# A change to a kernel

A Trainium2 kernel in raw Bass. Each change is traced through the code before it is run; then its result is given, and at the end why.

## The inputs

From the reference program:

~~~python
D_MODEL = 1024
BATCH = 1
SEQ = 512
DEPTH = 1
DEC_BATCH = 8
DEC_SEQ = 4
PAST_LEN = 4096
PAGE_SIZE = 128
HEAD_DIM = 64
Q_BLOCK = 128
NSA_HEADS = 8
NSA_KV_GROUPS = 2
NSA_HPG = NSA_HEADS // NSA_KV_GROUPS
CMP_LEN = 32
CMP_STRIDE = 16
CMP_HIDDEN = 2 * HEAD_DIM
SLC_LEN = 64
SLC_TOPN = 16
SLC_Q_BLOCK = 64
NSA_WIN = 512
FORCE_BONUS = 1.0e4
RWKV_HEADS = 8
RWKV_W = RWKV_HEADS * HEAD_DIM
R_DECAY = 64
R_ICLR = 64
R_GATE = 128
SHIFT_W = 3 * RWKV_W + R_DECAY + R_ICLR + R_GATE
GN_EPS = 64e-5
DIL_CONFIGS = ((128, 1), (512, 4), (2048, 16))
DIL_HPG = 4
DIL_HEADS = DIL_HPG * len(DIL_CONFIGS)
DIL_W = DIL_HEADS * HEAD_DIM
FF_HIDDEN = -(-8 * D_MODEL // (3 * 256)) * 256
NSA_Q = NSA_HEADS * HEAD_DIM
NSA_KV = 2 * NSA_KV_GROUPS * HEAD_DIM
NSA_GATE = 3 * NSA_HEADS
IN_SPLITS = (NSA_Q, NSA_KV, NSA_KV, NSA_KV, NSA_GATE, SHIFT_W, DIL_W, DIL_W, DIL_W, 3 * D_MODEL)
IN_W = sum(IN_SPLITS)
DEEPNORM_ALPHA = (2 * DEPTH) ** 0.25
DEEPNORM_BETA = (8 * DEPTH) ** -0.25
~~~

The reference program's inputs, by name, type and shape:

~~~text
x_prompt: float32 [1, 512, 1024]
x_sample: float32 [8, 4, 1024]
cache_nsa_cmp: float32 [1, 320, 2, 2, 128, 64]
cache_nsa_slc: float32 [1, 320, 2, 2, 128, 64]
cache_nsa_win: float32 [1, 8, 2, 2, 512, 64]
state_rwkv: float32 [1, 8, 8, 64, 64]
state_rwkv_shift: float32 [1, 8, 1, 1792]
cache_dil0: float32 [1, 8, 2, 4, 128, 64]
cache_dil1: float32 [1, 8, 2, 4, 512, 64]
cache_dil2: float32 [1, 8, 2, 4, 2048, 64]
page_table: int32 [8, 32]
c_prompt: float32 [1, 1024]
c_sample: float32 [8, 1024]
w_ada: float32 [1, 1024, 6144]
b_ada: float32 [1, 6144]
w_in: float32 [1, 1024, 8472]
phi_w1: float32 [1, 2, 32, 64, 128]
phi_pe: float32 [1, 2, 32, 64]
phi_w2: float32 [1, 2, 128, 64]
rw_mu: float32 [1, 1792]
rw_w0: float32 [1, 512]
rw_w2: float32 [1, 64, 512]
rw_a0: float32 [1, 512]
rw_a2: float32 [1, 64, 512]
rw_g2: float32 [1, 128, 512]
rw_kk: float32 [1, 512]
rw_ka: float32 [1, 512]
rw_rk: float32 [1, 8, 64]
rw_gn_g: float32 [1, 512]
rw_gn_b: float32 [1, 512]
w_br_a: float32 [1, 512, 1024]
w_br_b: float32 [1, 512, 1024]
w_br_c: float32 [1, 256, 1024]
w_o: float32 [1, 1024, 1024]
ln1_g: float32 [1, 1024]
ln1_b: float32 [1, 1024]
ln2_g: float32 [1, 1024]
ln2_b: float32 [1, 1024]
w_ffn1: float32 [1, 1024, 5632]
w_ffn2: float32 [1, 2816, 1024]
~~~

## The kernel

This version passes the check below. Parts that the changes do not touch are left out, as marked.

~~~python
import math
from contextlib import ExitStack
import numpy as np
import concourse.bass as bass
from concourse import mybir
P = 128
D = 1024
KD = D // P
SEQ = 512
DB, DT = 8, 4
NS = DB * DT
NT = SEQ + NS
HN = NT // 2
HD = 64
# ... lines 15 to 41 left out
TILE0 = {}
TILES = {}
GROUPS = []
_t = 0
for _n, _c, _w in SEGMENTS:
    TILE0[_n], TILES[_n] = _t, -(-_w // P)
# ... lines 48 to 67 left out
        self.eng, self.sem, self.n = eng, sem, 0
# ... lines 69 to 84 left out
def ps_maker(nc, ctx, phase):
    return lambda name, shape: ctx.enter_context(nc.psum_tensor(f"{phase}_{name}", shape, F32))
def conditioning(nc, a, m):
    with ExitStack() as ctx:
        sem, sb, ps = (f(nc, ctx, "ada") for f in (sem_maker, sb_maker, ps_maker))
# ... lines 90 to 101 left out
        loaded, xloaded, ploaded = sem("loaded"), sem("xloaded"), sem("ploaded")
        w_in = [sem(f"w{i}") for i in range(KD)]
        silu = sem("silu")
        xps, xev, cps, cev, mps, mev = (sem(s) for s in ("xps", "xev", "cps", "cev", "mps", "mev"))
        vch, modulated, high = sem("vch"), sem("modulated"), sem("high")
        with nc.Block() as block:
            @block.sync
            def _(sp):
                sp.dma_start(c9[0:1, :], a["c_prompt"]).then_inc(loaded, 16)
                sp.dma_start(c9[1:1 + DB, :], a["c_sample"]).then_inc(loaded, 16)
                sp.dma_start(m["ident"][:, :], a["c_ident"]).then_inc(loaded, 16)
                for k in range(KD):
                    sp.dma_start(wada[:, k, :], a["w_ada"][0, k * P:(k + 1) * P, 0:ADA_W]).then_inc(w_in[k], 16)
# ... lines 115 to 117 left out
                for name, rows in PROWS:
                    v = a[name][0]
                    if name == "rw_rk":
                        v = v.rearrange("h d -> (h d)")
# ... lines 122 to 127 stand in the diff
                nc.scalar.activation(c9[:, :], c9[:, :], ACT.Silu).then_inc(silu, 1)
                act.wait_ge(modulated, 1)
                for k in range(KD):
                    nc.scalar.activation(m["hh"][:, k], hT[:, k], ACT.Copy).then_inc(high, 1)
            @block.tensor
            def _(pe):
# ... lines 134 to 137 left out
                def turn(k):
# ... lines 139 to 142 left out
                    i.then_inc(xps, 1)
                for k in range(KD):
# ... lines 145 to 154 left out
                    pe.wait_ge(w_in[k], 16)
# ... lines 156 to 162 left out
            def _(dve):
# ... lines 164 to 169 left out
                for k in range(KD):
                    dve.wait_ge(xps, k + 1)
# ... lines 172 to 182 left out
                for k in range(KD):
                    dve.wait_ge(high, k + 1)
                    split_low(dve, m["hl"][:, k], hT[:, k], m["hh"][:, k]).then_inc(vch, 1)
# ... lines 186 to 212 left out
def split_low(eng, lo, x, hi):
    return eng.tensor_tensor(lo, x, hi.bitcast(F32), ALU.subtract)
# ... lines 215 to 232 left out
class Projection:
    NW = 3
    ORDER = ("pb", "kvc", "kvs", "kvw", "kc", "vc", "ga", "qa", "qc", "gm")
    UNSTORED = ("kvc", "vc")
    def __init__(self, nc, a, m, ctx):
        sem, sb, ps = (f(nc, ctx, "inp") for f in (sem_maker, sb_maker, ps_maker))
        self.nc, self.a, self.m = nc, a, m
        groups = [g for n in self.ORDER for g in GROUPS if TILE0[n] <= g[2] < TILE0[n] + TILES[n]]
        self.tiles = [(c + j * P, t0 + j, min(P, w - j * P)) for c, w, t0 in groups for j in range(-(-w // P))]
        of = lambda name: [n for n, x in enumerate(self.tiles) if 0 <= x[1] - TILE0[name] < TILES[name]]
        self.shift, self.gates = of("pb"), of("ga")
# ... lines 244 to 246 left out
        self.w = sb("w", [P, self.NW, KD, P])
        self.wh, self.wl = sb("wh", [P, 2, KD, P], F32R), sb("wl", [P, 2, KD, P], F32R)
        self.o = sb("o", [P, 3, NT])
        self.tok = sb("tok", [P, 2, 5, P])
        self.pbs = sb("pbs", [NS + 1, 2, P])
# ... lines 252 to 258 stand in the diff
        self.tstored = [sem(f"ts{i}") for i in range(2)]
        self.sstored = [sem(f"ss{i}") for i in range(2)]
        self.gstored = sem("gs")
        self.ch = sem("ch")
    def at(self, n, k=0.0):
        return n - 14 if n < 14 else (n - 14 + k / KD) * PACE
    def stores_before(self, n):
        return len([i for i in self.stored_tiles if i < n and i % 3 == n % 3])
    def turn_mark(self, n):
        return sum(2 if i in self.token or i in self.gates else 1 for i in self.turns if i < n)
    def sync(self, sp):
        a = self.a
        w_r = a["w_in"][0].rearrange("(k p) n -> p k n", p=P)
        def load(n):
            c, t, rows = self.tiles[n]
# ... lines 274 to 282 stand in the diff
                load(n + self.NW)
            yield self.at(n, KD + 1)
# ... lines 285 to 297 left out
        elif n in self.gates:
# ... lines 299 to 313 left out
    def tensor(self, pe):
        ident, acc, o = self.m["ident"], self.acc, self.o
# ... lines 316 to 332 left out
        for n, (c, t, rows) in enumerate(self.tiles):
            for k in range(KD):
                h, pair = k % 2, 2 * (k // 2)
                yield self.at(n, k)
                if k == 0:
                    pe.wait_ge(self.low, n + 1)
# ... lines 339 to 353 left out
    def scalar(self, act):
        nc, m = self.nc, self.m
        def cast(n):
            rows = self.tiles[n][2]
            act.wait_ge(self.loaded[n % self.NW], 16 * (n // self.NW + 1))
            if n >= 2:
                act.wait_ge(self.done, 2 * (n - 1))
            nc.scalar.activation(self.wh[:, n % 2, :, 0:rows], self.w[:, n % self.NW, :, 0:rows], ACT.Copy).then_inc(self.high, 1)
        def keep_prompt(n):
            act.wait_ge(self.turned, self.turn_mark(n) + 1)
            if n in self.token:
                i = self.token.index(n)
                if i >= 2:
                    act.wait_ge(self.tstored[i % 2], 32 * (i // 2))
                x = nc.scalar.activation(self.tok[:, i % 2, 0:4, :], self.tb[:, :].rearrange("p (t c) -> p t c", t=4), ACT.Copy)
            elif n in self.gates:
                x = nc.scalar.activation(m["gateP"][:, :, :], self.tb[:, :].rearrange("p (t c) -> p t c", t=4)[:, :, 0:24], ACT.Sigmoid)
            else:
# ... lines 372 to 374 left out
                x = nc.scalar.activation(self.pbs[:, f % 2, :], self.tb[0:NS + 1, 0:P], ACT.Copy)
            x.then_inc(self.kept, 1)
        def keep_sample(n):
            act.wait_ge(self.turned, self.turn_mark(n) + 2)
            if n in self.token:
                i = self.token.index(n)
                nc.scalar.activation(self.tok[0:NS, i % 2, 4, :], self.tb[0:NS, 0:P], ACT.Copy).then_inc(self.kept, 1)
# ... lines 382 to 388 left out
        for n, (c, t, rows) in enumerate(self.tiles):
# ... lines 390 to 401 left out
            for h in range(2):
                act.wait_ge(self.done, 2 * n + 1 + h)
                nc.scalar.activation(self.o[0:rows, n % 3, h * HN:(h + 1) * HN], self.acc[0:rows, h, 0:HN], ACT.Copy).then_inc(self.evac, 1)
    def vector(self, dve):
        for n, (c, t, rows) in enumerate(self.tiles):
            yield self.at(n - 1, 2.5) if n else self.at(0) - 0.9
            dve.wait_ge(self.high, n + 1)
            split_low(dve, self.wl[:, n % 2, :, 0:rows], self.w[:, n % self.NW, :, 0:rows], self.wh[:, n % 2, :, 0:rows]).then_inc(self.low, 1)
def new_prompt_rows(sp, a, out):
    TM = a["TM"]
    for name, col in (("cmp", 0), ("slc", 256), ("win", 512)):
        sp.dma_start(a[f"o_{name}_p"][0, 0].rearrange("v g t d -> t (v g) d"),
# ... lines 414 to 422 left out
        rows = TM[SEQ + b * DT:SEQ + (b + 1) * DT]
# ... lines 424 to 436 left out
    for name, w, heads, rows, cut in (("dil2", 2048, 8, 1, 28), ("dil1", 512, 8, 4, 4), ("win", 512, 4, 4, 4), ("dil0", 128, 8, 16, 1)):
        src = a["cache_nsa_win" if name == "win" else f"cache_{name}"][0].rearrange("b v h t d -> (b v h) (t d)")
        dst = a[f"o_{name}_s"][0].rearrange("b v h t d -> (b v h) (t d)")
# ... lines 440 to 446 left out
    for i, (dst, src) in enumerate(pieces):
# ... lines 448 to 462 left out
PROLOGUE = 17
PACE = 2.5
def start_of(t):
    return PROLOGUE + ITER * t
# ... lines 467 to 473 left out
class Mixer:
    def __init__(self, nc, a, m, ctx, proj):
        sem, sb, ps = (f(nc, ctx, "rw") for f in (sem_maker, sb_maker, ps_maker))
# ... lines 477 to 503 left out
        self.B, self.C, self.D = ps("B", [P, 2, 512]), ps("C", [P, 2, 512]), ps("D", [P, 512])
# ... lines 505 to 509 left out
        self.bonused, self.bsum, self.cumd, self.exps, self.final, self.turned, self.tkept = (
            sem(n) for n in ("bonused", "bsum", "cumd", "exps", "final", "turned", "tkept"))
# ... lines 512 to 518 left out
    at = staticmethod(lambda h: (slice((h % 2) * 64, (h % 2) * 64 + 64), h // 2))
# ... lines 520 to 661 left out
    def prepare_vector(self, dve):
# ... lines 663 to 671 left out
        for e in range(5):
# ... lines 673 to 741 left out
            dve.wait_ge(self.exps, 3 * e + 1)
# ... lines 743 to 753 left out
        pos, at = self.pos, self.at
# ... lines 755 to 801 left out
    def chunk_scalar(self, act):
        for t in range(4):
            yield start_of(t) + 8.4
            act.wait_ge(self.akd, t + 1)
            self.nc.scalar.activation(self.akv[:, t % 2, :], self.B[:, 0], ACT.Copy).then_inc(self.akk, 1)
            for l in range(1, NL):
                yield start_of(t) + 9.4 + (l - 1) * 1.8
                act.wait_ge(self.lvx, t * (NL - 1) + l)
                self.nc.scalar.activation(self.X, self.blocks(self.B[:, 0]), ACT.Copy).then_inc(self.xk, 1)
    def chunk_vector(self, dve):
# ... lines 812 to 814 left out
        mask = lambda n: masks[:, n:n + 1, :].to_broadcast([P, 8, CH])
        mask4 = lambda n: masks[:, n:n + 1, :].unsqueeze(1).to_broadcast([P, 2, 4, CH])
        split = lambda x: x.rearrange("p (a f) c -> p a f c", a=2)
        p = self.B[:, :, 0:4 * CH].rearrange("p a (f c) -> p a f c", c=CH)
# ... lines 819 to 825 stand in the diff
                        dve.wait_ge(self.lvy, (NL - 1) * t)
                    c_(dve.tensor_copy(split(lt), p))
# ... lines 828 to 838 left out
            for l in range(1, NL):
                lv = t * (NL - 1) + l
                if l + 1 < NL:
# ... lines 842 to 848 stand in the diff
                    c_.n += 1
                dve.tensor_tensor(TT, TT, self.blocks(self.B[:, 0]), ALU.subtract).then_inc(self.lvk, 1)
    def c_at(self, c, j):
        return start_of(c // 2 + 1) + 0.3 + ((c % 2) * 6 + j) * 1.4
    def state_tensor(self, pe):
        pos, at, C, S = self.pos, self.at, self.C, self.S
# ... lines 855 to 905 left out
    def state_scalar(self, act):
        c = Chain(act, self.sach)
        nc, C = self.nc, self.C
        for n in range(NCH):
# ... lines 910 to 914 left out
            nc.scalar.activation(self.U[cb, :], C[cb, 0], ACT.Copy, scale=-1.0).then_inc(self.uk, 1)
            act.wait_ge(self.osp, n + 1)
            nc.scalar.activation(self.m["obT"][:, :, n * CH:(n + 1) * CH], C[:, 1, 0:4 * CH].rearrange("p (f c) -> p f c", f=4),
                                 ACT.Copy).then_inc(self.ok, 1)
# ... lines 919 to 923 left out
    def state_vector(self, dve):
        C, S = self.C, self.S
# ... lines 926 to 928 left out
        for c in range(NCH):
# ... lines 930 to 934 left out
            dve.tensor_tensor(hp(self.X1[cb, :]), C[cb, :, 0:4 * CH], hp(self.akv[cb, t % 2, :]), ALU.add).then_inc(self.x1k, 1)
# ... lines 936 to 938 left out
            dve.tensor_tensor(S[:, :, :], S[:, :, :], self.gam[:, t % 2, :, c % 2:c % 2 + 1].to_broadcast([P, 4, HD]), ALU.mult).then_inc(self.sk, 1)
# ... lines 940 to 942 left out
            dve.tensor_tensor(oc, oc, f4(C[:, 1]), ALU.add).then_inc(self.oadd, 1)
# ... lines 944 to 949 left out
    def early_sync(self, sp):
        a, m = self.a, self.m
        yield -15
        sp.dma_start(m["pages"][:, :], a["page_lanes"]).then_inc(m["pages_in"], 16)
        sp.dma_start(m["lane"][:, :], a["c_lane"]).then_inc(m["pages_in"], 16)
# ... lines 955 to 957 left out
        sp.dma_start(m["first_w1"][:, :, :], w1[:, 0]).then_inc(m["w1_in"], 16)
        sp.dma_start(m["first_pe"][:, :], a["phi_pe"][0].rearrange("v l d -> (v l d)").rearrange("(c p) -> c p", p=P)).then_inc(m["w1_in"], 16)
    def early_vector(self, dve):
        m, pt = self.m, self.m["pages"]
        ch = Chain(dve, m["pages_done"])
        yield start_of(5) - 2
        dve.wait_ge(m["pages_in"], 32)
        ch(dve.tensor_scalar(pt[:, :], pt[:, :], 32.0, None, ALU.mult))
        ch(dve.tensor_tensor(pt[:, :], pt[:, :], m["lane"][:, 0:1].to_broadcast([P, 2 * DB]), ALU.add))
        for c in range(4):
            dve.tensor_scalar(m["pageidx"][:, c, :], pt[:, :], float(8 * c), None, ALU.add).then_inc(m["pages_ready"], 1)
    def early_pool(self, pool):
        yield start_of(5) + 19
        self.retired(pool)
        pool.wait_ge(self.m["pages_ready"], 4)
        for w in range(3):
            gather_pages(pool, self.a, self.m["pageidx"], self.m["first_pages"][:, (w + 2) % 4], self.m[f"got{w}"], 0, w)
    def norm_tensor(self, pe):
        m, D, ones = self.m, self.D, self.m["headones"]
        for i, e in enumerate(self.ORDER):
            w, cols = self.width(e), self.cols(e)
            o = m["obT"][:, :, cols]
            if e == 0:
                yield start_of(5) + 15
                pe.wait_ge(self.sample.back, 16)
# ... lines 983 to 1044 left out
class SampleRecurrence:
    HR = HD // 2
    HH = HR // 2
    def __init__(self, nc, a, m, ot, sem, sb):
# ... lines 1049 to 1056 left out
        self.loaded, self.ch, self.done, self.back = (sem(s) for s in ("sloaded", "sch", "sdone", "sback"))
    def load(self, sp):
        st, HR = self.a["state_rwkv"][0].rearrange("b h i j -> (b h) i j"), self.HR
        for ih in range(2):
            sp.dma_start(self.S[ih * 64:ih * 64 + 64], st[:, ih * HR:(ih + 1) * HR, :]).then_inc(self.loaded, 16)
            for b in range(DB):
                p0 = ih * 64 + b * 8
                rows = self.a["DQ"][b * DT:(b + 1) * DT]
                for t in range(DT):
                    sp.dma_start(self.q[t][p0:p0 + 8], rows[t, 0:5].rearrange("q (h d) -> h q d", h=8)).then_inc(self.loaded, 16)
                sp.dma_start(self.vs[p0:p0 + 8], rows[:, 5, :].rearrange("t (h d) -> h t d", h=8)[:, :, ih * HR:(ih + 1) * HR]).then_inc(self.loaded, 16)
    def vector(self, dve, start, pace):
        B = [P, self.HH, HD]
        over_i = lambda x: x.unsqueeze(1).to_broadcast(B)
        over_j = lambda x: x.unsqueeze(2).to_broadcast(B)
        c = Chain(dve, self.ch)
        for t in range(DT):
            r, d, k, kk, b = (self.q[t][:, j, :] for j in range(5))
            for i in range(2):
                at = start + pace * (2 * t + i)
                half = slice(i * self.HH, (i + 1) * self.HH)
                S, sa, v, o, tmp = self.S[:, half, :], self.sa[:, half], self.vs[:, t, half], self.o[:, t, half], self.tmp
                yield at
                if t == 0 and i == 0:
                    dve.wait_ge(self.loaded, 16 * (2 + 2 * DB * (DT + 1)))
                c(dve.tensor_tensor(tmp, S, over_i(kk), ALU.mult))
                yield at + 0.1 * pace
                c(dve.tensor_reduce(sa, tmp, AX, ALU.add))
                yield at + 0.2 * pace
                c(dve.tensor_tensor(S, S, over_i(d), ALU.mult))
                yield at + 0.3 * pace
                c(dve.tensor_tensor(tmp, over_j(sa), over_i(b), ALU.mult))
                yield at + 0.4 * pace
                c(dve.tensor_tensor(S, S, tmp, ALU.subtract))
                yield at + 0.5 * pace
                c(dve.tensor_tensor(tmp, over_j(v), over_i(k), ALU.mult))
                yield at + 0.6 * pace
                c(dve.tensor_tensor(S, S, tmp, ALU.add))
                yield at + 0.7 * pace
                c(dve.tensor_tensor(tmp, S, over_i(r), ALU.mult))
                yield at + 0.8 * pace
                c(dve.tensor_reduce(o, tmp, AX, ALU.add))
        dve.sem_inc(self.done, 1)
# ... lines 1100 to 1110 left out
def project_and_mix(nc, a, m):
    with ExitStack() as ctx:
        sem, sb = (f(nc, ctx, "rws") for f in (sem_maker, sb_maker))
        proj = Projection(nc, a, m, ctx)
        mix = Mixer(nc, a, m, ctx, proj)
        mix.sample = SampleRecurrence(nc, a, m, mix.ot, sem, sb)
        with nc.Block() as block:
            @block.sync
            def _(sp):
                weave(proj.sync(sp), mix.sync(sp), mix.early_sync(sp))
# ... lines 1121 to 1123 left out
            def _(pe):
                weave(proj.tensor(pe), mix.prepare_tensor(pe), mix.chunk_tensor(pe), mix.state_tensor(pe), mix.norm_tensor(pe))
            @block.scalar
            def _(act):
                weave(proj.scalar(act), mix.prepare_scalar(act), mix.chunk_scalar(act), mix.state_scalar(act), mix.norm_scalar(act))
# ... lines 1129 to 1135 stand in the diff
class Compression:
    NSEQ = DB
# ... lines 1138 to 1140 left out
        sem, sb, ps = (f(nc, ctx, "cmp") for f in (sem_maker, sb_maker, ps_maker))
# ... lines 1142 to 1144 left out
        self.rows = lambda h: P if h < 2 else SEQ // 16
# ... lines 1146 to 1174 left out
    def sync(self, sp):
# ... lines 1176 to 1178 left out
        sp.dma_start(self.w2[:, :, :], a["phi_w2"][0].rearrange("v h d -> h v d")).then_inc(self.loaded, 16)
# ... lines 1180 to 1214 left out
    def tensor(self, pe):
# ... lines 1216 to 1246 left out
        def project(w):
# ... lines 1248 to 1250 left out
            if w == 0:
                pe.wait_ge(self.loaded, 16)
# ... lines 1253 to 1265 left out
        pe.wait_ge(m["w1_in"], 32)
# ... lines 1267 to 1288 left out
    def scalar(self, act):
        nc = self.nc
        def high(w):
            if w >= 2:
                act.wait_ge(self.hd, w - 1)
            for k, at, x in self.keep_at(w):
                act.wait_ge(self.turned, k + 1)
                nc.scalar.activation(self.RTh[at], x, ACT.Copy).then_inc(self.high, 1)
# ... lines 1297 to 1317 left out
    def vector(self, dve):
# ... lines 1319 to 1331 left out
        def low(k, at, x):
# ... lines 1333 to 1378 left out
class Dilated:
    PIECE = 2048
    NB = 3
    NEW = 32
    def __init__(self, nc, a, m, ctx, cmp):
        sem, sb = (f(nc, ctx, "sdi") for f in (sem_maker, sb_maker))
# ... lines 1385 to 1387 left out
        self.qt = self.kv[0:NS, 2, 256:1024]
# ... lines 1389 to 1395 left out
        self.st = sb("st", [P, 6, 3, DT])
# ... lines 1397 to 1408 left out
    def load(self, eng, i):
        g, v, p = self.order[i]
        cache, done, buf = self.a[f"cache_dil{g}"][0], self.here[i % self.NB], self.kv[:, i % self.NB]
        for h in range(4):
            for s in range(4):
                dst = buf[NS * h + s:NS * (h + 1):4]
                if g == 0:
                    src = cache[:, v, h].rearrange("b (s j) d -> b s (j d)", s=4)[:, s]
                elif g == 1:
                    src = cache[:, v, h].rearrange("b (s c n) d -> b s c (n d)", s=4, c=4)[:, s, p]
                else:
                    src = cache[:, v, h].rearrange("b (s c i r) d -> b s c i (r d)", s=4, c=4, i=8)[:, s, p, :, 0:DT * HD]
                    dst = dst.rearrange("p (i n) -> p i n", i=8)
                eng.dma_start(dst, src).then_inc(done, 16)
# ... lines 1423 to 1489 left out
        nc, s, st = self.nc, self.s, self.st
# ... lines 1491 to 1499 left out
    def vector(self, dve):
        cmp, m = self.cmp, self.m
        q, qt, s, st, o, oo, new = self.q, self.qt, self.s, self.st, self.o, self.oo, self.new
# ... lines 1503 to 1517 left out
        ident = m["ident"][:, :].rearrange("p (j n) -> p j n", n=4)
# ... lines 1519 to 1525 left out
        at = [1.6]
# ... lines 1527 to 1587 left out
            dve.tensor_copy(m["ocT"][r, h // 2, SEQ:NT].rearrange("p (b t) -> p b t", t=DT),
                            cmp.pK[0:HD, 0, 0:P].rearrange("p (t h b) -> p h b t", t=DT, h=4)[:, h])
    def join(self, dve):
        st, u = self.st, self.JOIN
# ... lines 1592 to 1631 left out
    at = 0
# ... lines 1633 to 1636 left out
def trunk(nc, a, m):
    BR = (("w_br_b", "obT", 4, 1), ("w_br_a", "oaT", 4, 0), ("w_br_c", "ocT", 2, 2))
    NB = 10
# ... lines 1640 to 1642 left out
    raw = [("A", 0), ("A", 1), ("O", 0), ("A", 2)] + [x for n in range(2, KD) for x in ((("A", n + 1),) if n + 1 < KD else ()) + (("O", n - 1),)] + [("O", KD - 1)]
# ... lines 1644 to 1647 left out
    with ExitStack() as ctx:
        sem, sb, ps = (f(nc, ctx, "trk") for f in (sem_maker, sb_maker, ps_maker))
        w = sb("w", [P, 3, NB * P])
        wh, wl = sb("wh", [P, 2, NB * P], F32R), sb("wl", [P, 2, NB * P], F32R)
# ... lines 1652 to 1660 left out
        hh, hl = sb("hh", [P, KD, NT], F32R), sb("hl", [P, KD, NT], F32R)
# ... lines 1662 to 1685 left out
        prm, modT, ident = m["prm"], m["modT"], m["ident"]
        loaded = [sem(f"w{i}") for i in range(3)]
# ... lines 1688 to 1706 left out
        def slot(r):
            kind, i = raw[r]
            return i % 2 if kind == "A" else 2 if kind == "O" else i % 3
# ... lines 1710 to 1716 left out
        def taken(eng, r):
            kind, i = raw[r]
# ... lines 1719 to 1728 left out
        def pair(x, i):
# ... lines 1730 to 1739 left out
        SPLIT_AT = (0, 2 * P, NT)
# ... lines 1741 to 1756 left out
        with nc.Block() as block:
            @block.sync
            def _(sp):
                def load(r):
                    kind, i = raw[r]
                    s = slot(r)
                    before = [j for j in range(1, r) if slot(j) == s]
                    if before:
                        taken(sp, before[-1])
                    if kind == "A":
                        branch_weights(sp, a, w[:, s, :], i, loaded[s])
                        return
                    if kind == "O":
                        src, dst = a["w_o"][0][i * P:(i + 1) * P, :], w[:, s, 0:D]
                    elif i < N1:
                        t, u = i // 2, i % 2
                        src = w1r[:, :, u * FF + t * P:u * FF + (t + 1) * P]
                        dst = w[:, s, 0:KD * P].rearrange("p (k n) -> p k n", k=KD)
                    else:
                        c, p = (i - N1) // (NF // 2), (i - N1) % (NF // 2)
                        src = w2r[:, 2 * p:2 * p + 2, c * 512:(c + 1) * 512]
                        dst = w[:, s, 0:D].rearrange("p (k n) -> p k n", k=2)
                    sp.dma_start(dst, src).then_inc(loaded[s], 16)
# ... lines 1780 to 1849 left out
            def _(pe):
# ... lines 1851 to 1930 left out
                def half(i, h):
                    hi, lo = piece(i)
                    c0, c1 = SPLIT_AT[h:h + 2]
# ... lines 1934 to 2124 left out
            def _(dve):
# ... lines 2126 to 2181 left out
                def split(i):
# ... lines 2183 to 2189 left out
                    split_low(dve, pair(False, i), raw_rows(r)[:, 0:D], pair(True, i)).then_inc(wsplit, 1)
# ... lines 2191 to 2218 left out
                def modulated_low(e):
                    if e == 0:
# ... lines 2221 to 2227 left out
                        split_low(dve, hl[:, :, SEQ:NT], turned_s, hh[:, :, SEQ:NT]).then_inc(lod, 1)
# ... lines 2229 to 2279 left out
                def outcome(n, e):
                    q = slice(0, tok(e))
                    aggregate(e, bn2)
                    for _, c0, c1 in [x for x in OUT if x[0] == e]:
# ... lines 2284 to 2288 left out
                        dve.scalar_tensor_tensor(x, x, rstd(e), rowd[q, c0:c1], ALU.mult, ALU.add).then_inc(fin, 1)
# ... lines 2290 to 2315 left out
def prompt_attention(nc, a, m):
    SA = slopes(GRP * HPG)
    SC = slopes(12)
    units = []
# ... lines 2320 to 2326 stand in the diff
    NSLOT, NPT = 9, 3
    mod_at = [8 + 2 * l for l in range(KD)] + [30 + 2 * l for l in range(KD)]
    turn_at = [mod_at[KD - 1] + 3, mod_at[2 * KD - 1] + 3]
    win_at = mod_at[2 * KD - 1] + 2
    with ExitStack() as ctx:
        sem, sb, ps = (f(nc, ctx, "pat") for f in (sem_maker, sb_maker, ps_maker))
# ... lines 2333 to 2345 left out
        st = sb("st", [P, 4, 3, 3, 2])
        tot = sb("tot", [P, 4, 2, 2])
# ... lines 2348 to 2350 left out
        pM = ps("pM", [P, 512])
        wada = m["ringA"]
        mm = sb("mm", [P, 2, 512])
        loadedC, qs, sc, added, topped, ex, weighed, scaled, tr, ka, kd, pv, okept, ch = (
# ... lines 2355 to 2360 stand in the diff
            return s_hT[:, i] if i < 4 else s_own[:, i - 4]
        def item(w):
            qt, kind, heads = units[w // 3]
            return qt, kind, heads, w % 3
        def keys(w):
            qt, kind, _, b = item(w)
            if kind == "A" and b == 0:
                return 0, NC_P
            k0 = max(0, qt - 1) if kind == "C" and b == 0 else 0
            return k0, (qt + 1 - k0) * P
# ... lines 2371 to 2380 left out
        def score_operands(w, hh):
            qt, kind, heads, b = item(w)
# ... lines 2383 to 2390 left out
        def bias_operands(w, hh):
            qt, kind, heads, b = item(w)
# ... lines 2393 to 2397 left out
        def value_rows(w, hh):
            qt, kind, heads, b = item(w)
            h = heads[hh]
            k0, n = keys(w)
            if kind == "C":
                c0 = (4 * b + h) * HD
# ... lines 2404 to 2406 left out
        def place(w, hh):
            _, kind, heads, _ = item(w)
# ... lines 2409 to 2411 left out
        with nc.Block() as block:
            @block.sync
            def _(sp):
                for l in range(2 * KD):
# ... lines 2416 to 2418 left out
                    sp.dma_start(wada[:, l % 4, :], a["w_ada"][0, l % KD * P:(l % KD + 1) * P, t:t + ADA_W]).then_inc(wl[l % 4], 16)
                    if l == KD - 1:
                        for buf, name in ((qC, "qc"), (kC, "kc")):
                            t = TILE0[name] * P
# ... lines 2423 to 2429 left out
            def _(pool):
# ... lines 2431 to 2442 stand in the diff
                        window_load(pool, a, m, w - win_at)
            @block.tensor
            def _(pe):
                def score(w):
# ... lines 2447 to 2449 left out
                    for hh in range(2):
                        q, k = score_operands(w, hh)
# ... lines 2452 to 2458 stand in the diff
                    for k in range(-(-n // P)):
                        c = min(P, n - k * P)
                        for hh in range(2):
                            i = pe.transpose(pX[0:c, hh, k * P:(k + 1) * P], slot(w)[:, hh, k * P:k * P + c], m["ident"][:, :])
                    i.then_inc(tr, 1)
                def values(w):
                    copied(pe, w)
                    if w % 6 == 0 and w:
                        pe.wait_ge(okept, w // 6)
                    vs = [value_rows(w, hh) for hh in range(2)]
                    for k in range(len(vs[0])):
                        for hh in range(2):
                            v = vs[hh][k]
# ... lines 2472 to 2477 stand in the diff
                        if l == KD:
                            pe.wait_ge(mread, 1)
                        pe.wait_ge(wl[l % 4], 16 * (l // 4 + 1))
                        modulation_step(pe, pM[:, :], m["cT"], wada[:, l % 4, :], l % KD).then_inc(mstep, 1)
                    if i in turn_at:
                        n = turn_at.index(i)
                        pe.wait_ge(mevac, n + 1)
                        modulation_turn(pe, pM[:, :], mm[:, n], m["ident"]).then_inc(mturned, 1)
                    if i < NW:
# ... lines 2487 to 2490 left out
                        score(i)
# ... lines 2492 to 2497 stand in the diff
                def exps(w):
                    _, kind, _, b = item(w)
                    u, n = w // 3, keys(w)[1]
                    act.wait_ge(topped, w + 1 if kind == "A" else 3 * u + 3)
                    for hh in range(2):
                        bias = st[:, u % 4, 0, b, hh:hh + 1] if kind == "A" else tot[:, u % 4, 0, hh:hh + 1]
                        i = nc.scalar.activation(slot(w)[:, hh, 0:n], slot(w)[:, hh, 0:n], ACT.Exp, bias=bias, scale=-1.0,
# ... lines 2505 to 2510 stand in the diff
                        h = i - 30
                        x = qC[h % 2 * HD:(h % 2 + 1) * HD, h // 2, :]
                        x = nc.scalar.activation(x, x, ACT.Copy, scale=-HD ** -0.5 / SC[h])
                        if h == 11:
                            x.then_inc(qs, 1)
                    if i + 1 in turn_at:
                        n = turn_at.index(i + 1)
                        act.wait_ge(mstep, KD * (n + 1))
                        nc.scalar.activation(mm[:, n, :], pM[:, :], ACT.Copy).then_inc(mevac, 1)
                    w = i - TURN
                    if w >= 0 and not by_dve(w):
                        if w >= NPT:
                            act.wait_ge(pv, w - NPT + 1)
                        r, c = min(keys(w)[1], P), width(w)
                        act.wait_ge(tr, w + 1)
                        nc.scalar.activation(pT[0:r, w % NPT, :, 0:c], pX[0:r, :, 0:c], ACT.Copy).then_inc(ka, 1)
# ... lines 2527 to 2535 stand in the diff
                dve.wait_ge(m["pat_in"], 16 * 6)
                def biased(w):
# ... lines 2538 to 2541 left out
                    _, _, _, b = item(w)
                    for hh in range(2):
                        dm, slope = bias_operands(w, hh)
                        dve.tensor_tensor_reduce(slot(w)[:, hh, 0:n], pS[:, w % 2, hh, 0:n], dm, slope, BIG, ALU.add, ALU.min,
                                                 st[:, w // 3 % 4, 0, b, hh:hh + 1]).then_inc(added, 1)
                def top(w):
                    _, kind, _, b = item(w)
# ... lines 2549 to 2551 left out
                    if kind == "A" and b == 0:
                        i = dve.tensor_scalar(x, x, 1e20, None, ALU.min)
                    if kind == "C" and b == 2:
                        i = dve.tensor_reduce(tot[:, u % 4, 0, :], st[:, u % 4, 0, :, :].rearrange("p b h -> p h b"), AX, ALU.min)
                    if (kind, b) in (("A", 0), ("C", 2)):
# ... lines 2557 to 2559 left out
                def weights(u):
                    qt, kind, heads = units[u]
# ... lines 2562 to 2567 stand in the diff
                        c(dve.reciprocal(den, den))
                        for hh in range(2):
                            i = dve.tensor_tensor(x[:, :, hh], den[:, :, hh], m["gateP"][:, qt, 3 * heads[hh]:3 * heads[hh] + 3], ALU.mult)
                        c(i)
                        dve.sem_inc(weighed, 1)
                    else:
                        t = tot[:, u % 4, 1, :]
                        c(dve.tensor_reduce(t, den.rearrange("p b h -> p h b"), AX, ALU.add))
                        dve.reciprocal(t, t).then_inc(weighed, 1)
                for i in range(NW + VAL + 1):
                    if i - 1 in turn_at:
                        n = turn_at.index(i - 1)
                        dve.wait_ge(mturned, n + 1)
                        c(modulation_rows(dve, m, pM[:, :], (2 + 2 * n) * KD))
# ... lines 2582 to 2599 stand in the diff
                    w = i - TURN
                    if 0 <= w < NW and by_dve(w):
                        if w >= NPT:
                            dve.wait_ge(pv, w - NPT + 1)
                        r, n = min(keys(w)[1], P), width(w)
                        dve.wait_ge(tr, w + 1)
# ... lines 2606 to 2612 stand in the diff
    t = TILE0["qa"] * P
    for g in range(GRP):
# ... lines 2615 to 2628 left out
    for i, name in enumerate(("kvw", "kvs")):
        sp.dma_start(m["KN"][:, i, :], a["PT"][TILE0[name] * P:(TILE0[name] + 1) * P, SEQ:NT]).then_inc(done, 16)
# ... lines 2631 to 2635 left out
    dst = m["ringA"][:, 2 * v + b // 4, :].rearrange("p (b g c) -> p b g c", b=4, g=GRP)[:, b % 4]
    pool.dma_start(dst, a["cache_nsa_win"][0, b, v].rearrange("g (p l) d -> p g (l d)", l=4)).then_inc(m["win_in"][v], 16)
class SampleAttention:
# ... lines 2639 to 2641 left out
        sem, sb, ps = (f(nc, ctx, "sna") for f in (sem_maker, sb_maker, ps_maker))
# ... lines 2643 to 2660 left out
        self.st = sb("st", [P, 2, 8])
        self.mx, self.sum = sb("mx", [P, 2, 9]), sb("sum", [P, 2, 9])
        self.pK, self.pS, self.pO, self.pM = ps("pK", [P, 3, 512]), ps("pS", [P, 2, 512]), ps("pO", [P, 512]), ps("pM", [P, 2, 512])
# ... lines 2664 to 2692 left out
    def slot(self, piece):
        i = self.place[piece] % self.R
        if i >= self.R - 2:
            return self.ringC[i - self.R + 2]
        return self.m["ringA"][:, i] if i < 4 else self.ringB[:, i - 4]
# ... lines 2698 to 2741 left out
        for dst, src in ((self.wbias, self.a["c_wbias"]), (self.base, self.a["c_base"])):
# ... lines 2743 to 2745 left out
    def tensor(self, pe):
        m, QD, KT, pK, pS, pM, ident = self.m, self.QD, self.KT, self.pK, self.pS, self.pM, self.m["ident"]
# ... lines 2748 to 2754 left out
        for x in self.steps:
# ... lines 2756 to 2796 left out
            elif x[0] in ("WK", "K"):
# ... lines 2798 to 2811 left out
                for j in range(4):
                    c0 = (l0 + 2 * (j % 2)) * HD
# ... lines 2814 to 2918 left out
    def scalar(self, act):
        nc = self.nc
        for x in self.steps:
# ... lines 2922 to 2932 left out
            elif x[0] == "X":
# ... lines 2934 to 2938 left out
                nc.scalar.activation(self.s[:, g, r], self.s[:, g, r], ACT.Exp, bias=self.st[:, g, 5:6], accum_out=self.sum[:, g, c:c + 1]).then_inc(self.ex, 1)
                if self.by_act(x):
                    dst, src = self.keep(act, x)
                    nc.scalar.activation(dst, src, ACT.Copy).then_inc(self.eva, 1)
            elif x[0] == "F":
                act.wait_ge(self.ft, x[1] + 1)
                self.place_out(lambda dst, src: nc.scalar.activation(dst, src, ACT.Copy), x[1], 1).then_inc(self.a1, 1)
# ... lines 2946 to 2952 left out
    def vector(self, dve):
        m, QD, s, sw, st, mx, selb, gd = self.m, self.QD, self.s, self.sw, self.st, self.mx, self.selb, self.m["gd"]
        pM, pS, score, top, bm = self.pM, self.pS, self.score, self.top, self.bm
# ... lines 2956 to 2975 left out
        for x in self.steps:
            if x[0] in ("WK", "K", "WX", "X") and not self.by_act(x):
                dst, src = self.keep(dve, x)
                dve.tensor_copy(dst, src).then_inc(self.evd, 1)
                if x[0] == "WX":
                    g = x[1]
                    dve.wait_ge(self.nt, g + 1)
                    dve.tensor_copy(self.pn[:, g, :], pM[0:NS, 0, g * P:(g + 1) * P]).then_inc(self.nk, 1)
# ... lines 2984 to 3003 left out
            elif x[0] == "C3":
                dve.wait_ge(self.ci, 1)
                dve.tensor_copy(self.imp[:, :, :], pM[:, 0, 0:2 * NBLK].rearrange("p (g j) -> p g j", g=2)).then_inc(self.cik, 1)
# ... lines 3007 to 3062 left out
            elif x[0] == "F":
                g = x[1]
                dve.wait_ge(self.ex, 8 * g + 8)
# ... lines 3066 to 3072 left out
            if x[0] == "X" and x[1] % 8 == 0:
                g = x[1] // 8
                dve.wait_ge(self.nt, 3 + g)
                dve.tensor_copy(self.pn[:, 2 + g, :], pM[0:NS, 0, (2 + g) * P:(3 + g) * P]).then_inc(self.nk, 1)
# ... lines 3077 to 3095 left out
            def _(dve):
                sna.vector(dve)
# ... lines 3098 to 3103 stand in the diff
        def sb(name, shape, dt=F32):
            return ctx.enter_context(nc.sbuf_tensor(name, shape, dt))
        m = {
            "w0": nc.alloc_sbuf_tensor_at("w0", [P, 10 * P], F32, offset=W0_AT),
            "ident": sb("ident", [P, P]), "headones": sb("headones", [P, P]),
# ... lines 3109 to 3112 left out
        m["pageidx"] = nc.alloc_sbuf_tensor_at("pageidx", [P, 4, 2 * DB], I32, offset=PAGE_AT)
        m["pages"] = nc.alloc_sbuf_tensor_at("pages", [P, 2 * DB], I32, offset=PAGE_AT + 256)
        m["lane"] = nc.alloc_sbuf_tensor_at("lane", [P, 1], I32, offset=PAGE_AT + 320)
# ... lines 3116 to 3122 stand in the diff
        with ExitStack() as mixer:
            m["obT"] = mixer.enter_context(nc.sbuf_tensor("obT", [P, 4, NT], F32))
# ... lines 3125 to 3129 left out
            for name, chunks in (("oaT", 4), ("ocT", 2)):
# ... lines 3131 to 3235 left out
~~~

## The check

Each version is built for the chip and then run in the instruction-level simulator with its race detector on. The run must end, and the outputs must be finite and agree with the reference within bounds. A version can fail by a data race, a semaphore race, a deadlock, NaN or inf, wrong values, a read of memory that it has not written, or a refusal by the build. The simulator fills memory that was never written with NaN and refuses most reads of bytes that still belong to an earlier tile.

## Change 1, to the kernel above

~~~diff
--- before.py
+++ after.py
@@ -122,6 +122,11 @@
                     sp.dma_start(prow[PROW[name]:PROW[name] + rows, :],
                                  v.rearrange("(r c) -> r c", c=P)).then_inc(ploaded, 16)
                 sp.dma_start(m["headones"][:, :], a["c_headones"]).then_inc(ploaded, 16)
+                sp.wait_ge(xps, KD)
+                w_r = a["w_in"][0].rearrange("(k p) n -> p k n", p=P)
+                c0 = [g[0] for g in GROUPS if g[2] == TILE0["pb"]][0]
+                for n in range(3):
+                    sp.dma_start(m["first_w"][:, n], w_r[:, :, c0 + n * P:c0 + (n + 1) * P]).then_inc(m[f"w_loaded{n}"], 16)
             @block.scalar
             def _(act):
                 act.wait_ge(loaded, 48)
@@ -252,7 +257,7 @@
         self.gate = sb("gate", [P, 5, 24])
         self.acc = ps("acc", [P, 2, 512])
         self.tb = ps("tb", [P, 512])
-        self.loaded = [sem(f"w{i}") for i in range(self.NW)]
+        self.loaded = [m[f"w_loaded{i}"] for i in range(self.NW)]
         self.high, self.low, self.done, self.evac, self.turned, self.kept, self.sig = (
             sem(s) for s in ("high", "low", "done", "evac", "turned", "kept", "sig"))
         self.stored = [sem(f"st{i}") for i in range(3)]
@@ -274,9 +279,6 @@
             if n >= self.NW:
                 sp.wait_ge(self.low, n - self.NW + 1)
             sp.dma_start(self.w[:, n % self.NW, :, 0:rows], w_r[:, :, c:c + rows]).then_inc(self.loaded[n % self.NW], 16)
-        yield self.at(0) - 2
-        for n in range(self.NW):
-            load(n)
         for n, (c, t, rows) in enumerate(self.tiles):
             if n + self.NW < len(self.tiles):
                 yield self.at(n, -3)
@@ -819,7 +821,7 @@
         for t in range(4):
             TT = self.TT[:, t % 2]
             for n in range(5):
-                yield start_of(t) + 3.5 + n
+                yield start_of(t) + 3.3 + n
                 dve.wait_ge(self.prod, 5 * t + n + 1)
                 if n == 0:
                     if t:
@@ -842,7 +844,7 @@
                     yield start_of(t) + 9.5 + (l - 1) * 1.8
                     dve.wait_ge(self.lvx, lv)
                     dve.tensor_tensor(ltm, lt, mask(l + 1), ALU.mult).then_inc(self.masked, 1)
-                yield start_of(t) + 10.5 + (l - 1) * 1.8
+                yield start_of(t) + 10.1 + (l - 1) * 1.8
                 dve.wait_ge(self.lvy, lv)
                 if l + 1 < NL:
                     dve.tensor_tensor(T, T, self.blocks(self.B[:, 1]), ALU.subtract).then_inc(self.pch, 1)
@@ -1129,7 +1131,7 @@
             @block.vector
             def _(dve):
                 weave(proj.vector(dve), mix.prepare_vector(dve), mix.chunk_vector(dve), mix.state_vector(dve), mix.norm_vector(dve),
-                      mix.sample.vector(dve, PROLOGUE + 6, 10), mix.early_vector(dve))
+                      mix.sample.vector(dve, PROLOGUE + 8, 9.8), mix.early_vector(dve))
             @block.gpsimd
             def _(pool):
                 weave(mix.pool(pool), shift_caches(pool, proj, a, m["copied"]), mix.early_pool(pool))
@@ -2320,7 +2322,7 @@
     for qt in range(4):
         for n in (0, 2):
             units += [(qt, "A", (n, HPG + n + 1)), (qt, "A", (n + 1, HPG + n))]
-    units += [(qt, "C", (h, h + 1)) for qt in range(4) for h in (0, 2)]
+    units += [(qt, "C", (h, h + 1)) for qt in (3, 2, 1, 0) for h in (0, 2)]
     NU = len(units)
     NW = 3 * NU
     TURN, VAL = 6, 8
@@ -2355,6 +2357,8 @@
             sem(n) for n in ("loadedC", "qs", "sc", "added", "topped", "ex", "weighed", "scaled", "tr", "ka", "kd", "pv", "okept", "ch"))
         wl = [sem(f"wl{i}") for i in range(4)]
         mstep, mevac, mturned, mread = (sem(n) for n in ("mstep", "mevac", "mturned", "mread"))
+        spread, inv_kept = sem("spread"), sem("inv_kept")
+        NA = len([x for x in units if x[1] == "A"])
         NLOADC = 16 * 4
         def slot(w):
             i = w % NSLOT
@@ -2431,12 +2435,13 @@
                 for w in range(NW):
                     qt, kind, heads, b = item(w)
                     u, n = w // 3, keys(w)[1]
-                    if b == 0:
-                        pool.wait_ge(weighed, u + 1)
-                    for hh in range(2):
-                        x = slot(w)[:, hh, 0:n]
-                        i = pool.tensor_scalar(x, x, st[:, u % 4, 2, b, hh:hh + 1] if kind == "A" else tot[:, u % 4, 1, hh:hh + 1], None, ALU.mult)
-                    i.then_inc(scaled, 1)
+                    if kind == "A":
+                        if b == 0:
+                            pool.wait_ge(weighed, u + 1)
+                        for hh in range(2):
+                            x = slot(w)[:, hh, 0:n]
+                            i = pool.tensor_scalar(x, x, st[:, u % 4, 2, b, hh:hh + 1], None, ALU.mult)
+                        i.then_inc(scaled, 1)
                     if w == win_at:
                         pool.wait_ge(mstep, 2 * KD)
                     if win_at <= w < win_at + 2 * DB:
@@ -2452,7 +2457,10 @@
                         i = pe.matmul(pS[:, w % 2, hh, 0:n], q, k, start=True, stop=True)
                     i.then_inc(sc, 1)
                 def turn(w):
-                    pe.wait_ge(scaled, w + 1)
+                    if item(w)[1] == "A":
+                        pe.wait_ge(scaled, w + 1)
+                    else:
+                        pe.wait_ge(ex, w + 1)
                     if w:
                         copied(pe, w - 1)
                     n = keys(w)[1]
@@ -2472,6 +2480,18 @@
                             i = pe.matmul(place(w, hh), v, pT[0:v.shape[0], w % NPT, hh, k * P:(k + 1) * P],
                                           start=(w % 3 == 0 and k == 0), stop=(w % 3 == 2 and k == len(vs[0]) - 1))
                     i.then_inc(pv, 1)
+                def inverse_rows(pair):
+                    u = NA + 2 * pair
+                    pe.wait_ge(weighed, u + 2)
+                    if pair:
+                        pe.wait_ge(inv_kept, pair)
+                    else:
+                        pe.wait_ge(mread, 2)
+                    for x in (u, u + 1):
+                        for hh in range(2):
+                            i = pe.matmul(pM[hh * HD:(hh + 1) * HD, x % 2 * P:(x % 2 + 1) * P],
+                                          tot[:, x % 4, 1, hh:hh + 1].to_broadcast([P, HD]), m["ident"][:, :], start=True, stop=True)
+                    i.then_inc(spread, 1)
                 for i in range(NW + VAL):
                     if i in mod_at:
                         l = mod_at.index(i)
@@ -2492,6 +2512,8 @@
                     if TURN <= i < NW + TURN:
                         turn(i - TURN)
                     if VAL <= i:
+                        if i % 6 == 5 and i >= 3 * NA + 11:
+                            inverse_rows((i - 3 * NA - 11) // 6)
                         values(i - VAL)
             @block.scalar
             def _(act):
@@ -2505,6 +2527,8 @@
                                                  accum_out=st[:, u % 4, 1, b, hh:hh + 1])
                     i.then_inc(ex, 1)
                 for i in range(NW + TURN):
+                    if 3 * NA + 2 <= i < NW + 2:
+                        exps(i - 2)
                     if 30 <= i < 42:
                         if i == 30:
                             act.wait_ge(loadedC, NLOADC)
@@ -2527,9 +2551,6 @@
                     if i < NW:
                         if item(i)[1] == "A":
                             exps(i)
-                        elif i % 3 == 2:
-                            for x in (i - 2, i - 1, i):
-                                exps(x)
             @block.vector
             def _(dve):
                 c = Chain(dve, ch)
@@ -2562,6 +2583,8 @@
                     dve.wait_ge(ex, 3 * u + 3)
                     if u >= 4:
                         dve.wait_ge(tr, 3 * u - 9)
+                    if u >= NA + 4:
+                        dve.wait_ge(spread, (u - NA - 2) // 2)
                     den, x = st[:, u % 4, 1], st[:, u % 4, 2]
                     if kind == "A":
                         c(dve.tensor_scalar(den, den, 1e-30, None, ALU.max))
@@ -2582,18 +2605,26 @@
                         if n:
                             c(dve.tensor_scalar(m["modT"][:, 4 * KD:5 * KD, :], m["modT"][:, 4 * KD:5 * KD, :], 1.0, None, ALU.add))
                         dve.sem_inc(mread, 1)
+                    if i % 6 == 0 and i >= 3 * NA + 12:
+                        pair = (i - 3 * NA - 12) // 6
+                        dve.wait_ge(spread, pair + 1)
+                        dve.tensor_copy(m["ocT"][:, 0:2, (3 - pair) * P:(4 - pair) * P], pM[:, 0:2 * P].rearrange("p (n t) -> p n t", n=2)).then_inc(inv_kept, 1)
                     w = i - VAL - 1
                     if w >= 0 and w % 6 == 5:
-                        dve.wait_ge(pv, w + 1)
                         qt, kind, heads, _ = item(w)
+                        if kind == "A":
+                            dve.wait_ge(pv, w + 1)
                         qc = slice(qt * P, (qt + 1) * P)
                         o = pO[:, 0:2 * P].rearrange("p (n t) -> p n t", n=2)
                         if kind == "A":
                             n = min(heads) // 2
                             dst = m["oaT"][:, n:n + 3:2, qc]
+                            dve.tensor_copy(dst, o).then_inc(okept, 1)
                         else:
                             dst = m["ocT"][:, 0:2, qc]
-                        dve.tensor_copy(dst, o).then_inc(okept, 1)
+                            dve.wait_ge(inv_kept, (w // 3 - NA + 1) // 2)
+                            dve.wait_ge(pv, w + 1)
+                            dve.tensor_tensor(dst, o, dst, ALU.mult).then_inc(okept, 1)
                     if i < NW:
                         biased(i)
                         top(i)
@@ -2606,7 +2637,7 @@
                         dve.tensor_copy(pT[0:r, w % NPT, :, 0:n], pX[0:r, :, 0:n]).then_inc(kd, 1)
                     if i % 3 == 0 and 1 <= i // 3 <= NU and units[i // 3 - 1][1] == "A":
                         weights(i // 3 - 1)
-                    if i % 3 == 1 and 1 <= i // 3 <= NU and units[i // 3 - 1][1] == "C":
+                    if i % 3 == 2 and 1 <= i // 3 <= NU and units[i // 3 - 1][1] == "C":
                         weights(i // 3 - 1)
 def sample_loads(sp, a, m):
     done = m["sna_in"]
@@ -3098,6 +3129,7 @@
 W0_AT = 224128
 PAGE_AT = 228608
 R_AT = 117056
+W_AT = 64704
 W1_AT = 177568
 def build(nc, a):
     with ExitStack() as ctx:
@@ -3116,7 +3148,8 @@
         m["first_pages"] = nc.alloc_sbuf_tensor_at("first_pages", [P, 4, 2, 1024], F32, offset=R_AT)
         m["first_w1"] = nc.alloc_sbuf_tensor_at("first_w1", [P, 16, P], F32, offset=W1_AT)
         m["first_pe"] = nc.alloc_sbuf_tensor_at("first_pe", [32, P], F32, offset=W1_AT + 8192)
-        for name in ("pages_in", "pages_done", "pages_ready", "got0", "got1", "got2", "w1_in"):
+        m["first_w"] = nc.alloc_sbuf_tensor_at("first_w", [P, 3, KD, P], F32, offset=W_AT)
+        for name in ("w_loaded0", "w_loaded1", "w_loaded2", "pages_in", "pages_done", "pages_ready", "got0", "got1", "got2", "w1_in"):
             m[name] = ctx.enter_context(nc.semaphore(name))
         for name in ("copied", "shift_rows_out", "token_rows_out", "sample_state_out", "prompt_state_out", "y_out0", "w0_in"):
             m[name] = ctx.enter_context(nc.semaphore(name))
~~~

### Trace

1. The hunks, in order.
   - Conditioning, SP: after `sp.wait_ge(xps, KD)`, three DMAs into `m["first_w"]`, each adding 16 to `w_loaded{n}`.
   - Projection: `self.loaded` becomes those semaphores, and the three opening `load(n)` calls go.
   - `chunk_vector` and `sample.vector`: weave times move.
   - Attention units: the C order becomes qt 3, 2, 1, 0.
   - Semaphores `spread` and `inv_kept`, and `NA`.
   - Pool scales A only, and `turn` waits on `ex` for C.
   - `inverse_rows` on PE writes bank `pM`.
   - Scalar issues C exps at `i - 2`.
   - `weights(u)` gains a `spread` wait, and C runs at `i % 3 == 2`.
   - DVE copies `pM` to `ocT`, then multiplies `pO` in.
   - Build: `W_AT`, `first_w`, three semaphores.

2. Who writes `self.w` for tiles 0 to 2? `self.w = sb("w", [P, self.NW, KD, P])` is unchanged, while the DMAs write `first_w`, shape [P, 3, 8, 128], 12288 bytes per partition at 64704. The data reaches `self.w` only if the allocator places it at 64704. The shapes agree byte for byte. The kernel already places `w0`, `first_pages` and `first_w1` at fixed offsets, but the allocations below `inp_w` are in left-out lines. No printed line contradicts 64704; none proves it.

3. Are those bytes dead in conditioning? `turn(k)` adds one to `xps`, and DVE waits `k + 1`, so KD = 8 marks the last transpose. A buffer read only through those transposes is then free. Which buffer lies at 64704 is left out. The wait has the right form for the x rows. PE completes matmuls in program order, which the Trainium skill's TensorE page states, so the eighth increment covers the earlier seven.

4. Semaphore counts. Slot 0 gets 16 from the early DMA. `cast(0)` waits 16; `load(3)` waits `low >= 1` and adds 16; `cast(3)` waits 32. The second DMA on a slot is issued only after the first was consumed, so no increments mix. The columns are `c0 + n * P`; `pb` heads `ORDER` and is 1792 wide, 14 full tiles, so rows are 128 for all three. `m` gets the semaphores in `build` ahead of the phases. The removed block carried no wait of its own.

5. Weave times. In `chunk_vector` the waits `prod` and `lvy` keep their values; only the DVE queue position moves, by 0.2 and 0.4. Could DVE now wait before work that PE needs first? The PE times are left out. The lvy step still follows the 9.5 step inside the same generator. Sample steps run from 25 to 17 + 8 + 9.8*7.8 = 101.44, against 101 before. No printed cycle follows.

6. Counts in attention: NA = 16, NU = 24, NW = 72, 3*NA = 48. Scalar exps for C: i = 50 gives w = 48, and i = 73 gives w = 71. A ends at i = 47, so `ex` remains in w order. `exps(48)` waits `topped` 51, from DVE i = 50. `turn(48)` on PE is at i = 54 and waits `ex` 49, from Scalar i = 50. `turn` for A still waits `scaled` up to 48, which Pool provides.

7. `weights(u)` for C runs at i = 3u + 5: u = 16 at 53, waiting `ex` 51 from Scalar i = 52; u = 23 at 74, inside range 81. `weighed` stays ordered, as u = 15 ran at i = 48.

8. `inverse_rows` runs at PE i = 59, 65, 71, 77, pairs 0 to 3. Pair 0 waits `weighed` 18, from DVE i = 56. Pair 3 waits 24, from DVE i = 74. DVE copies at i = 60, 66, 72, 78 with `spread` 1 to 4. Pair 1 waits `inv_kept` 1. Could it cycle? DVE i = 60 needs PE i = 59, which needs DVE 56; the chain descends each time.

9. Is `tot[:, x % 4, 1]` overwritten before PE reads it? Unit 20 reuses slot 0: `(20 - 16 - 2) // 2` = 1, so it waits for pair 0. Units 22 and 23 wait 2 or (23 - 18)//2 = 2, which covers units 18 and 19. Closed by `dve.wait_ge(spread, (u - NA - 2) // 2)`. Component 0 of slot 0 is rewritten by `top` of unit 20 at i = 62, after `weights(16)` waited for its exps.

10. Is `pM` safe? Its earlier users end with `mread` 2 at DVE i = 48, and pair 0 waits for that. Four single matmuls with `start=True` share the bank. The PSUM page of the Trainium skill says a first matmul clears written bits, not data, and nothing here accumulates later, so earlier quarters survive. PE and DVE alternate through `spread` and `inv_kept`, so no bank meeting there.

11. Values and legality. The stationary operand is `tot[:, x % 4, 1, hh:hh + 1]` broadcast to [P, 64]; the moving operand is `ident`. Output [d, t] equals the inverse at query t. Rows are hh*64, a column-tile start of 0 or 64; columns 0:128 for even units and 128:256 for odd, matching `o` as n = 0, 1. Moving the factor beyond the PV sum is linear, and all three b share one total. Column `(3 - pair) * P` matches qt 3, 2, 1, 0.

12. The final multiply. w = 53 at DVE i = 62 waits `inv_kept` (17 - 16 + 1)//2 = 1 and `pv` 54. w = 71 at i = 80 waits (23 - 15)//2 = 4, made at i = 78. `tensor_tensor(dst, o, dst)` has one PSUM input. The DVE page warns that queue order does not make a read-after-write safe; `inv_kept` on the copy closes that. `okept` is still incremented once per two units in both branches.

13. Slot reuse at w + 9 rests on `biased`, whose opening waits are left out. The last reader of a C slot is still the transpose signalled by `tr`; dropping the Pool scaling removes an accessor and adds none. Window loads on Pool for w >= 48 run earlier, but `mstep >= 16` at w = 46 already freed `ringA`.

14. The attention rewrite closes on its counts. The riskiest new access is the early DMA at `W_AT`: its timing is guarded by `sp.wait_ge(xps, KD)`, while the address match with `inp_w` cannot be shown. If that were off, unwritten data would reach `cast(0)`. The forecast is a pass, with that address and the unseen PE weave times as remaining doubt.

Verdict before the run: it passes the check (chance of passing: 74 in 100).

### Result

The version read memory that it had not written, or went out of bounds.

~~~text
RuntimeError: Attempt to read data for sbuf tensor inp_w (id: 30) accessed memory that's potentially conflicting with
  - first_w_56 (line 3151, 
~~~

## Why change 1 failed

Another version passed the same check. Against the failing version:

~~~diff
--- before.py
+++ after.py
@@ -267,6 +267,8 @@
         self.ch = sem("ch")
     def at(self, n, k=0.0):
         return n - 14 if n < 14 else (n - 14 + k / KD) * PACE
+    def raw(self, n):
+        return self.m["first_w"][:, n] if n < self.NW else self.w[:, n % self.NW]
     def stores_before(self, n):
         return len([i for i in self.stored_tiles if i < n and i % 3 == n % 3])
     def turn_mark(self, n):
@@ -360,7 +362,7 @@
             act.wait_ge(self.loaded[n % self.NW], 16 * (n // self.NW + 1))
             if n >= 2:
                 act.wait_ge(self.done, 2 * (n - 1))
-            nc.scalar.activation(self.wh[:, n % 2, :, 0:rows], self.w[:, n % self.NW, :, 0:rows], ACT.Copy).then_inc(self.high, 1)
+            nc.scalar.activation(self.wh[:, n % 2, :, 0:rows], self.raw(n)[:, :, 0:rows], ACT.Copy).then_inc(self.high, 1)
         def keep_prompt(n):
             act.wait_ge(self.turned, self.turn_mark(n) + 1)
             if n in self.token:
@@ -408,7 +410,7 @@
         for n, (c, t, rows) in enumerate(self.tiles):
             yield self.at(n - 1, 2.5) if n else self.at(0) - 0.9
             dve.wait_ge(self.high, n + 1)
-            split_low(dve, self.wl[:, n % 2, :, 0:rows], self.w[:, n % self.NW, :, 0:rows], self.wh[:, n % 2, :, 0:rows]).then_inc(self.low, 1)
+            split_low(dve, self.wl[:, n % 2, :, 0:rows], self.raw(n)[:, :, 0:rows], self.wh[:, n % 2, :, 0:rows]).then_inc(self.low, 1)
 def new_prompt_rows(sp, a, out):
     TM = a["TM"]
     for name, col in (("cmp", 0), ("slc", 256), ("win", 512)):
~~~

The deciding rule is the checker's: it "refuses most reads of bytes that still belong to an earlier tile". The change allocates `first_w` with `alloc_sbuf_tensor_at` at `offset=W_AT`, and the SP queue fills it. It also removes the opening `load(n)` calls, which had written tiles 0 to 2 into `self.w`, the tensor named `inp_w`. `cast(n)` still reads `self.w[:, n % self.NW, :, 0:rows]`.

For tiles 0 to 2 no printed instruction writes `inp_w` before that read. At least some of the bytes it reads belong to `first_w`, hence the refusal, which names `inp_w` and `first_w`. The message does not name the reading instruction. It is likely `cast(0)`, since `split_low` waits on `high`.

The repair adds `raw(n)`, which returns `first_w` for `n < self.NW` and the ring afterwards. Both readers, `cast` and the `split_low` call, use it. From tile 3 on, `load` has written the ring under its own name.

The addresses are unchanged, so this corrects ownership of the read. If `inp_w` starts exactly at 64704, a chip would fetch the same bytes either way, and only the checker objects. That base is not printed, so harm on a chip stays open (not run). With another base, the failing version would read wrong weights.

The trace in hindsight. Step 2 went wrong. It asked the right question, then said "The data reaches `self.w` only if the allocator places it at 64704" and reduced the matter to an address match. It assumed that equal bytes under another name count as written. The stated check refuses most reads of bytes belonging to an earlier tile. The printed lines already showed a write to `m["first_w"][:, n]`, the removed `load(n)` loop, and readers still using `self.w`. No unseen address was needed to forecast a failure: with an exact match the read meets another tensor's bytes, and without one at least some of the bytes read lack their data.

Step 14 repeated the error by naming the address match, beside the unseen PE weave times, as the remaining doubt. Step 4 is right about the semaphore counts, but they order the transfer and do not settle which tensor owns the bytes. The recounted attention numbers in steps 6 to 12 hold, and the trace named no second fault.

To carry over. When a prefetch moves a buffer's first loads to a fixed-address alias, check that each early reader names the tensor that was written. For most reads, a matching offset and semaphore count do not satisfy this checker.
